# A change to a kernel

A Trainium2 kernel in raw Bass. Each change is traced through the code before it is run; then its result is given, and at the end why.

## The inputs

From the reference program:

~~~python
D_MODEL = 2048
BATCH = 1
SEQ = 256
DEPTH = 2
HEAD_DIM = 128
A_HEADS = 6
A_HALF = HEAD_DIM // 2
A_WIDTH = A_HEADS * HEAD_DIM
B_HEADS = 6
B_WIDTH = B_HEADS * HEAD_DIM
B_Q_RANK = 512
B_KV_RANK = 256
IDX_HEADS = 16
IDX_DIM = 64
TOPK_MAX = 256
C_GROUPS = 4
C_GROUP_DIM = 128
C_WIDTH = C_GROUPS * C_GROUP_DIM
CHUNK = 128
MIX_WIDTH = A_WIDTH + B_WIDTH + C_WIDTH
IN_SIZES = (A_WIDTH, A_WIDTH, A_WIDTH, B_Q_RANK, B_KV_RANK, IDX_DIM, IDX_HEADS, C_WIDTH, C_WIDTH)
IN_COLS = sum(IN_SIZES)
MEM_LEN = 256
X_HEADS = 4
X_DIM = 128
FFN_HIDDEN = ((-(-8 * D_MODEL // 3) + 255) // 256) * 256
REL_BUCKETS = 32
REL_MAX_DIST = 128
REL_HEADS = A_HEADS + B_HEADS
Q_BLOCK = 128
EPS = 1e-6
DEPTH_2 = 1
HEAD_DIM_2 = 64
N_Q_HEADS = D_MODEL // 128
N_KV_HEADS = 4
Q_PER_KV = N_Q_HEADS // N_KV_HEADS
ATTN_W = N_Q_HEADS * HEAD_DIM_2
KV_W = N_KV_HEADS * HEAD_DIM_2
WINDOW = 128
BLOCK = 128
SSM_W = D_MODEL // 2
GROUP = 16
N_GROUPS = SSM_W // GROUP
STATE = 64
NORM_EPS = 1e-6
def setup_inputs(seed=0):
    out = dict(first_inputs(seed))
    for name, value in second_inputs(seed + 1).items():
        if name != "x":
            out[name + "_2"] = value
    return out
def setup_inputs(seed=0):
    import zlib
    import numpy as np
    out = dict(_drawn_inputs(seed))
    spreads = {}
    factors = {'c_ln_g': 2.932,
     'c_ln_b': 6.368,
     'norm_w_2': 8.0,
     'q_norm_w_2': 8.0,
     'k_norm_w_2': 8.0,
     'sinks_2': 8.0,
     'A_re_2': 64.0,
     'A_im_2': 64.0,
     'log_dt_2': 64.0,
     'B_re_2': 64.0,
     'B_im_2': 64.0,
     'C_re_2': 64.0,
     'C_im_2': 64.0,
     'b_glu_2': 53.093}
    for name, (base, spread) in spreads.items():
        noise = np.random.default_rng([zlib.crc32(name.encode()), seed]).standard_normal(out[name].shape)
        drawn = base * np.exp(spread * noise) if base else spread * noise
        out[name] = __import__('jax').numpy.asarray(drawn.astype(out[name].dtype))
    for name, factor in factors.items():
        out[name] = (out[name] * factor).astype(out[name].dtype)
    return out
~~~

## The kernel

This version passes the check below. Parts that the changes do not touch are left out, as marked.

~~~python
import math
from contextlib import ExitStack
import concourse.bass as bass
import numpy as np
from concourse import mybir
F32 = mybir.dt.float32
F32R = mybir.dt.float32r
ALU = mybir.AluOpType
ACT = mybir.ActivationFunctionType
AX = mybir.AxisListType
P = 128
D = 2048
KD = D // P
T = 256
NT = T // P
L = 2
HA, HB, HX = 6, 6, 4
# ... lines 18 to 23 left out
KU = 2
W = 512
SLOTS = 4
# ... lines 27 to 30 left out
        self.name, self.kchunks, self.width, self.form = name, kchunks, width, form
        self.unit, self.index = unit, index
        self.ku = KU * W // width if name in PACKED else KU
        self.units = kchunks // self.ku
        self.parity, self.turn = index % 2, index // 2
        self.end = unit + self.units
        self.blocks = width // P
def plan(specs):
    groups, unit = {}, 0
    for n, (name, kchunks, width, form) in enumerate(specs):
# ... lines 41 to 59 left out
LG, LU = plan(LAYER)
# ... lines 61 to 73 left out
SG, SU = plan(SECOND)
# ... lines 75 to 79 left out
    units = [("unit", g, n) for g in groups for n in range(g.units)]
# ... lines 81 to 100 left out
    for tag, at, pitch, late in (("b", ends["uk1"] + 2, 2.7, (1, 2, 3, 4)),
                                 ("a", ends["va1"] - 2.4, 2, (1, 1.35, 2.35, 3.35))):
# ... lines 103 to 186 left out
    def __init__(self, layer, turn=None):
        self.layer, self.turn = layer, turn
    def n(self, kind, count):
        per, step, before = COUNTS[kind] if isinstance(kind, str) else (kind, 0, 0)
        if self.layer is None:
            return count
        value = self.layer * per + (before + count)
        return value if self.turn is None or not step else self.turn * step + value
# ... lines 195 to 213 left out
def build(nc, stream, x, mem, x_cols, mem_cols, params, rows, post_g, sparams, sinks, onehot, rel, b_rows, c_pack, out,
          toep_scratch, mem_scratch, turn_scratch, map_scratch, b_scratch, u_scratch):
    ctx = ExitStack()
    with ctx:
        place = [nc.sbuf_base + (-nc.sbuf_base) % 512]
        base = place[0]
        ctx.enter_context(nc.sbuf_tensor("arena", [P, (nc.sbuf_usable_end - base) // 4 - 16], F32))
# ... lines 221 to 228 left out
        hi = [sb(f"hi{s}", [P, KU, W], F32R) for s in range(SLOTS)]
        lo = [sb(f"lo{s}", [P, KU, W], F32R) for s in range(SLOTS)]
        h = sb("h", [P, NT, D])
        x_at = place[0]
        xh = sb("xh", [P, KD, T], F32R)
        xl = sb("xl", [P, KD, T], F32R)
# ... lines 235 to 245 left out
        ident = sb("ident", [P, P])
# ... lines 247 to 266 left out
        cq = sb("cq", [P, NT, W])
# ... lines 268 to 281 left out
        qxT = at_offset("qxT", r_at + 8192, [P, HX, T])
# ... lines 283 to 347 left out
        acc = [ctx.enter_context(nc.psum_tensor(f"acc{n}", [P, NT, W], F32)) for n in range(2)]
        tp = [ctx.enter_context(nc.psum_tensor(f"tp{n}", [P, 4, T], F32)) for n in range(2)]
        accC = [a[:, :, :].rearrange("p a (b t) -> p (a b) t", t=T) for a in acc]
        def sem(name):
            return ctx.enter_context(nc.semaphore(name))
        raw_loaded = [sem(f"raw_loaded{s}") for s in range(SLOTS)]
# ... lines 354 to 359 stand in the diff
        tp_read = [sem(f"tp_read{n}") for n in range(2)]
        const_ready = sem("const_ready")
        start_loaded = sem("start_loaded")
# ... lines 363 to 384 left out
        h_quads = sem("h_quads")
# ... lines 386 to 393 left out
        x_pair = sem("x_pair")
        x_half = sem("x_half")
# ... lines 396 to 412 left out
        x_split = sem("x_split")
# ... lines 414 to 474 left out
        pss, prs = small[:, 240:248].rearrange("p (t n) -> p t n", t=NT), small[:, 4:6]
# ... lines 476 to 505 left out
        def take_turn(pe, pos, turn):
            pe.wait_ge(tp_read[turn % 2], pos.n("turn2", turn // 2 + 1))
            return tp[turn % 2]
        def see_turn(eng, pos, turn):
            eng.wait_ge(tp_full, pos.n("turn", turn + 1))
            return tp[turn % 2]
        def after_turn(eng, pos, turn):
            eng.wait_ge(tp_read[turn % 2], pos.n("turn2", turn // 2 + 2))
        def see_group(eng, pos, g):
            eng.wait_ge(unit_used, pos.n("unit", g.end + SLOTS))
            return (accC if g.form == "C" else acc)[g.parity]
        def after_group(eng, pos, g):
            eng.wait_ge(acc_read[g.parity], pos.n("acc", g.turn + 2))
# ... lines 519 to 547 left out
        def _(sp):
# ... lines 549 to 552 left out
            for s in range(SLOTS):
                sp.wait_ge(split_done, s + 1)
                sp.dma_start(flat(raw[s]), stream[s * P:(s + 1) * P, :]).then_inc(raw_loaded[s], 16)
                load_mem(s + 1, max(2, 4 * s), 4 * s + 4)
            with sp.Fori(1, (MU + L * LU + SU) // SLOTS) as i:
                for s in range(SLOTS):
                    sp.wait_ge(split_done, i * SLOTS + (s + 1))
# ... lines 560 to 564 left out
            for t in range(NT):
                if t == 0:
                    sp.wait_ge(out_first, 1)
                else:
                    after_group(sp, Pos(L), SG["out3"])
                sp.dma_start(out[t * P:(t + 1) * P, 3 * W:4 * W], h[:, t, 3 * W:4 * W]).then_inc(out_stored, 16)
# ... lines 571 to 577 stand in the diff
                        pe.wait_ge(acc_read[g.parity], pos.n("acc", g.turn + 1))
                        if also_read is not None:
                            also_read()
                    if unit_ready is not None:
                        unit_ready(n)
                    if quad_ready is not None and n % 2 == 0:
                        quad_ready(n // 2)
                    s = (g.unit + n) % SLOTS
# ... lines 586 to 591 stand in the diff
                            for t in range(NT):
                                o = a[:, t, 0:g.width]
                                ah, al = a_h[:, c, t * P:(t + 1) * P], a_l[:, c, t * P:(t + 1) * P]
                                nc.tensor.matmul(o, ah, high, start=first, stop=False)
                                nc.tensor.matmul(o, ah, low, start=False, stop=False)
                                last = nc.tensor.matmul(o, al, high, start=False, stop=final)
                        else:
                            for b in range(g.blocks):
                                o = a[:, b, :]
                                wh, wl = hi[s][:, k, b * P:(b + 1) * P], lo[s][:, k, b * P:(b + 1) * P]
                                nc.tensor.matmul(o, wh, a_h[:, c, :], start=first and b % 2 == 0, stop=False,
                                                 skip_group_check=True)
                                nc.tensor.matmul(o, wh, a_l[:, c, :], start=False, stop=False, skip_group_check=True)
                                last = nc.tensor.matmul(o, wl, a_h[:, c, :], start=False, stop=final,
                                                        skip_group_check=True)
                    last.then_inc(unit_used, 1)
            def first_unit(pos, g, a_h, a_l):
                s = g.unit % SLOTS
                pe.wait_ge(acc_read[g.parity], pos.n("acc", g.turn + 1))
                pe.wait_ge(hi_done, g.unit + 1)
# ... lines 612 to 617 left out
                pe.wait_ge(split_done, g.unit + 1 + SLOTS)
# ... lines 619 to 622 left out
                last.then_inc(unit_used, 1)
            def last_product(pos, g, a_h, a_l, also_read=None):
# ... lines 625 to 628 left out
                for t in range(NT):
                    for n in range(early, g.units):
                        if n == 0 and t == 0:
                            pe.wait_ge(acc_read[g.parity], pos.n("acc", g.turn + 1))
# ... lines 633 to 635 left out
                        if t == 0:
                            pe.wait_ge(split_done, pos.n("unit", g.unit + n + 1 + SLOTS))
                        for k in range(KU):
                            c = n * KU + k
                            ah, al = a_h[:, c, t * P:(t + 1) * P], a_l[:, c, t * P:(t + 1) * P]
                            nc.tensor.matmul(a[:, t, :], ah, hi[s][:, k, :], start=c == 0, stop=False)
                            nc.tensor.matmul(a[:, t, :], ah, lo[s][:, k, :], start=False, stop=False)
                            last = nc.tensor.matmul(a[:, t, :], al, hi[s][:, k, :], start=False,
                                                    stop=c == g.kchunks - 1)
                        if t == NT - 1:
# ... lines 646 to 651 stand in the diff
                    last = nc.tensor.transpose(o[:, c, t * P:(t + 1) * P], src, ident[:, :])
                if ends:
                    last.then_inc(tp_full, 1)
            def norm(pos, k, tag, turns):
# ... lines 656 to 663 left out
                def quad_ready(q):
                    after_turn(pe, pos, turns[f"{tag}{q}"])
                    if q < 2:
                        transposes(pos, turns[f"{tag}{q + 2}"], part(q + 2, range(NT)))
                return quad_ready
# ... lines 669 to 675 stand in the diff
                def tile(o, q, t):
                    for c in range(4):
                        last = nc.tensor.transpose(o[:, c, t * P:(t + 1) * P],
                                                   h[:, t, (4 * q + c) * P:(4 * q + c + 1) * P], ident[:, :])
                    return last
                def quad(q):
                    o = take_turn(pe, pos, turns[f"{tag}{q}"])
                    for t in range(NT):
                        pe.wait_ge(h_quads, pos.n(24, 8 * k + 2 * q + t + 1))
                        last = tile(o, q, t)
                    last.then_inc(tp_full, 1)
                both = [take_turn(pe, pos, turns[f"{tag}{q}"]) for q in (0, 1)]
# ... lines 688 to 711 stand in the diff
                    if n % 2 == 0:
                        pe.wait_ge(x_half, pos.n(12, n // 2 + 1))
                    else:
                        after_turn(pe, pos, LTP[f"pre{n // 2}"])
                return unit_ready
# ... lines 717 to 723 stand in the diff
                                also_read=squared)
            pe.sem_inc(unit_used, SLOTS)
            pe.wait_ge(const_ready, 1)
            pos = Pos(None)
            def mem_ready(n):
                pe.wait_ge(mem_half, n + 1)
                if n == 2:
                    pe.wait_ge(start_loaded, 32)
                    pe.wait_ge(acc_read[1], 1)
# ... lines 733 to 747 left out
            for n in range(MG["mem_k1"].units):
                product(pos, MG["mem_k1"], xh, xl, only=n, quad_ready=lambda q: pe.wait_ge(mem_split, q + 1))
            product(pos, MG["mem_v1"], xh, xl)
            for layer in range(L):
                pos = Pos(layer)
                ready = raw_norm(pos, 0, "pre", LTP, LG["cq"]) if layer else given_rows(pos)
                for step, *at in MIX:
                    if step == "unit":
                        g, n = at
                        if g is LG["qi0"] and n == 0:
# ... lines 758 to 764 stand in the diff
                            product(pos, g, ckh, ckl, only=n)
                    elif step == "rsb":
                        pe.wait_ge(rs_spread, pos.n(1, 1))
# ... lines 768 to 776 left out
                    elif step == "ix":
# ... lines 778 to 787 left out
                        last.then_inc(tp_full, 1)
                    elif step == "bL":
# ... lines 790 to 795 left out
                        for hh in range(2):
                            hd = 2 * hp + hh
                            last = nc.tensor.matmul(o[:, hh, 0:P * (i + 1)], qbT[:, hd, i * P:(i + 1) * P],
                                                    kbT[:, hd, 0:P * (i + 1)], start=True, stop=True)
                        last.then_inc(tp_full, 1)
                    elif step == "aL":
# ... lines 802 to 812 left out
                        last.then_inc(tp_full, 1)
# ... lines 814 to 818 left out
                    elif step == "bV":
# ... lines 820 to 823 left out
                        for hh in range(2):
                            hd = 2 * hp + hh
# ... lines 826 to 829 left out
                        last.then_inc(tp_full, 1)
                    elif step == "aV":
# ... lines 832 to 838 left out
                        for hh in range(2):
                            hd = 2 * hp + hh
# ... lines 841 to 844 left out
                        last.then_inc(tp_full, 1)
# ... lines 846 to 851 left out
                    elif step == "c":
# ... lines 853 to 857 left out
                                w = PC["c_w"].start + g * P
                                last = nc.tensor.matmul(o[:, g, t * P:(t + 1) * P], cv[:, t, g * P:(g + 1) * P],
                                                        par[:, w:w + P], start=True, stop=True)
# ... lines 861 to 875 stand in the diff
                            last.then_inc(x_logits, 1)
                    last.then_inc(tp_full, 1)
                values = acc[LG["xq"].parity]
                for i in range(NT):
# ... lines 880 to 889 left out
                    last.then_inc(tp_full, 1)
                for i in range(NT):
                    for m in range(2):
                        pe.wait_ge(x_copied, pos.n(4, 2 * i + m + 1))
                        for hd in (2 * m, 2 * m + 1):
                            for b in range(NT):
# ... lines 896 to 903 stand in the diff
                    pe.wait_ge(gated, pos.n("gated", j + 1))
                    transposes(pos, LTP[f"h{j}"], [(c, t, hm[j % 2][:, t, c * P:(c + 1) * P])
                                                   for c in range(4) for t in range(NT)])
                def down(pos, j):
                    after_turn(pe, pos, LTP[f"h{j}"])
                    for n in range(4):
                        if n == 3 and j == NJ - 2:
                            across(pos, NJ - 1)
                        product(pos, LG[f"down{j}_{n}"], hTh, hTl)
                def hidden(pos, j):
                    product(pos, LG[f"gate{j}"], xh, xl)
# ... lines 915 to 921 stand in the diff
                        hidden(Pos(layer, turn), j)
                for j in (NJ - 2, NJ - 1):
                    hidden(pos, j)
                after_turn(pe, pos, LTP[f"h{NJ - 1}"])
                for n in range(3):
                    product(pos, LG[f"down{NJ - 1}_{n}"], h2h, h2l)
# ... lines 928 to 934 stand in the diff
                transposes(pos, STP[f"rsb{t}"], [(0, 0, rs_wide2[:, t, :])])
            product(pos, SG["kv"], xh, xl)
            for step, *at in SMIX:
                if step == "unit":
# ... lines 939 to 952 left out
                elif step == "wL":
# ... lines 954 to 964 left out
                    last.then_inc(tp_full, 1)
# ... lines 966 to 970 left out
                elif step == "wV":
# ... lines 972 to 982 left out
                    last.then_inc(tp_full, 1)
                elif step == "inputs":
# ... lines 985 to 991 left out
                    last.then_inc(tp_full, 1)
                elif step == "outputs":
# ... lines 994 to 1002 left out
                    last.then_inc(tp_full, 1)
            for n in range(2):
                product(pos, SG[f"glub{n}"], ysh, ysl,
                        quad_ready=None if n else lambda q: pe.wait_ge(ys_split, q + 1))
# ... lines 1007 to 1011 left out
            for n in range(4):
                product(pos, SG[f"sp{n}"], prh, prl,
                        quad_ready=None if n else lambda q: pe.wait_ge(glu_split, q + 1))
# ... lines 1015 to 1029 left out
            def ahead(self, pos, g, limit=LU + SLOTS):
                while self.next < min(g.end + self.LEAD, limit):
                    self.split(pos, self.next)
                    self.next += 1
# ... lines 1034 to 1040 left out
        def _(act):
            def split(pos, u):
                s = u % SLOTS
                act.wait_ge(raw_loaded[s], pos.n("raw", 16 * (u // SLOTS + 1)))
                act.wait_ge(unit_used, pos.n("unit", u + 1))
                w = width_of(pos, u)
                nc.scalar.activation(hi[s][:, :, 0:w], raw[s][:, :, 0:w], ACT.Copy).then_inc(hi_done, 1)
            units = Splitter(split)
            def copy_group(pos, g, out, func=ACT.Copy):
                units.ahead(pos, g)
                a = see_group(act, pos, g)
                a = a[:, 0:g.blocks, :] if g.form == "C" else a[:, :, 0:g.width]
                nc.scalar.activation(out, a, func).then_inc(acc_read[g.parity], 1)
            def scaled_group(pos, g, out, func=ACT.Copy):
# ... lines 1055 to 1058 left out
                last.then_inc(acc_read[g.parity], 1)
# ... lines 1060 to 1074 left out
            def norm(pos, k, tag, turns, gain, src, g):
                squares_in(pos, src, k)
                across_high(pos, tag, turns, gain, g)
            def raw_norm(pos, k, tag, turns, gain, g):
# ... lines 1079 to 1089 stand in the diff
                    a = acc[g.parity]
                    if n == 3:
                        units.before(pos, g, g.units + (not added) - units.LEAD, LU + SLOTS)
# ... lines 1093 to 1138 left out
            for q in range(4):
                if q:
                    units.before(pos, MG["mem_k0"], (-3, -2, -1, 1)[q], MU)
                if q == 3:
                    act.wait_ge(toep_full, 1)
                    nc.scalar.activation(toep[:, :], acc[1][0:12, 0, 0:TOEP], ACT.Copy).then_inc(toep_copied, 1)
# ... lines 1145 to 1173 left out
            for q in range(4):
# ... lines 1175 to 1177 left out
                act.wait_ge(unit_used, g.unit + 2 * q + 2 + SLOTS)
# ... lines 1179 to 1181 left out
            def mem_values(l):
# ... lines 1183 to 1189 left out
                last.then_inc(acc_read[g.parity], 1)
# ... lines 1191 to 1209 left out
            for q in range(4):
                g = MG["mem_v1"]
                units.before(pos, g, 2 * q + 1, MU + SLOTS)
                act.wait_ge(unit_used, g.unit + 2 * q + 2 + SLOTS)
                for c in range(4 * q, 4 * q + 4):
                    last = nc.scalar.activation(xh[:, c, :], xT[:, c, :], ACT.Copy, scale=pcol("mix_pre_g", c))
                    if c % 2:
                        last.then_inc(x_pair, 1)
# ... lines 1218 to 1224 left out
            for layer in range(L):
# ... lines 1226 to 1234 left out
                for step, *at in MIX:
# ... lines 1236 to 1321 left out
                    elif step == "mix":
# ... lines 1323 to 1328 left out
                            act.wait_ge(gated_c, pos.n(1, 1))
                        act.wait_ge(unit_used, pos.n("unit", LG["cu"].unit + 2 * s + 2 + SLOTS))
                        nc.scalar.activation(xh[:, 4 * s:4 * s + 4, :], mixT[:, 4 * n:4 * n + 4, :], ACT.Copy)\
# ... lines 1332 to 1339 stand in the diff
                        act.wait_ge(x_max, pos.n(4, 2 * i + m + 1))
                        o = tp[LTP[f"xL{i}"] % 2]
                        for hd in (2 * m, 2 * m + 1):
                            last = nc.scalar.activation(xe[i][:, hd, :], o[:, hd, :], ACT.Exp, scale=rsx[:, i:i + 1],
# ... lines 1344 to 1364 left out
                def gate(pos, j):
# ... lines 1366 to 1374 left out
                    last.then_inc(acc_read[g.parity], 1)
# ... lines 1376 to 1461 left out
            def ahead(name):
                units.ahead(pos, SG[name], SU)
            def read_out(name, out, func=ACT.Copy):
# ... lines 1465 to 1467 left out
                nc.scalar.activation(out, a[:, :, :], func).then_inc(acc_read[g.parity], 1)
            def scaled_out(name, out, func=ACT.Copy):
# ... lines 1470 to 1474 left out
                last.then_inc(acc_read[g.parity], 1)
# ... lines 1476 to 1484 left out
            def mix_high(q):
                o = see_turn(act, pos, STP[f"mix{q}"])
                nc.scalar.activation(xh[:, 4 * q:4 * q + 4, :], o[:, :, :], ACT.Copy).then_inc(mix_hi, 1)
# ... lines 1488 to 1606 left out
            for n in range(2):
# ... lines 1608 to 1615 left out
                last.then_inc(acc_read[g.parity], 1)
# ... lines 1617 to 1629 left out
        def _(dve):
            def split(pos, u):
                s = u % SLOTS
                dve.wait_ge(hi_done, pos.n("unit", u + 1))
                w = width_of(pos, u)
                nc.vector.tensor_tensor(lo[s][:, :, 0:w], raw[s][:, :, 0:w], hi[s][:, :, 0:w].bitcast(F32),
                                        ALU.subtract).then_inc(split_done, 1)
            units = Splitter(split)
            def norm(pos, k, tag, turns, gain, src, g, keep=None):
# ... lines 1639 to 1643 left out
                for q in range(4):
                    if q >= 2:
                        units.before(pos, g, 2 * q - 4, g.end)
                    dve.wait_ge(x_hi, pos.n("hi", HIS.get(f"{tag}{q}", q) + 1))
# ... lines 1648 to 1653 left out
                    last.then_inc(tp_read[turns[f"{tag}{q}"] % 2], 1)
            def gains(n):
                return gpost[:, n * W:(n + 1) * W].unsqueeze(1).to_broadcast([P, NT, W])
            def branch_out(pos, k, groups, add=False):
# ... lines 1658 to 1662 left out
                for n, g in enumerate(groups):
# ... lines 1664 to 1679 left out
                    if not add and n < 3:
                        nc.vector.tensor_tensor(part[:, 1, :], a[:, 1, :], row_gain, ALU.mult).then_inc(y_taken, 1)
                        dve.wait_ge(first_squares, pos.n(6, 3 * k + n + 1))
                        nc.vector.tensor_tensor(part[:, 0, :], a[:, 0, :], row_gain, ALU.mult)\
                          .then_inc(acc_read[g.parity], 1)
                    elif not add:
                        dve.wait_ge(out_squares, pos.n(15, 5 * k + 4))
# ... lines 1687 to 1693 stand in the diff
                    elif n < 2:
                        nc.vector.tensor_tensor(part, part, a[:, :, :], ALU.add).then_inc(acc_read[g.parity], 1)
                        dve.wait_ge(out_squares, pos.n(15, 5 * k + n + 1))
                        nc.vector.tensor_tensor(part, part, gains(n), ALU.mult)
                    elif n == 2:
                        nc.vector.tensor_tensor(part[:, 0, :], part[:, 0, :], a[:, 0, :], ALU.add).then_inc(y_third, 1)
                        nc.vector.tensor_tensor(part[:, 1, :], part[:, 1, :], a[:, 1, :], ALU.add)\
                          .then_inc(acc_read[g.parity], 1)
                    else:
                        nc.vector.tensor_tensor(part[:, 0, :], part[:, 0, :], a[:, 0, :], ALU.add).then_inc(y_half, 1)
                        first_sums()
                        units.before(pos, g, g.units - units.LEAD, LU + SLOTS)
                        see_group(dve, pos, g)
# ... lines 1707 to 1719 stand in the diff
                if q == 3 and add:
                    nc.vector.tensor_tensor(y[:, :, cols], y[:, :, cols], gains(q), ALU.mult)
                if add:
                    dve.drain()
                for t in range(NT):
# ... lines 1725 to 1744 stand in the diff
            def maxima(k, src, heads, S, scale):
                nc.vector.tensor_reduce(mx[k % 2][:, 0:heads], src, AX.X, ALU.max)
                dve.drain()
                nc.vector.tensor_scalar(nmx[k % 2][:, 0:heads], mx[k % 2][:, 0:heads], -scale, None, ALU.mult)\
                  .then_inc(max_ready, 1)
            dve.sem_inc(split_done, SLOTS)
            for n in range(2):
                dve.sem_inc(acc_read[n], 1)
# ... lines 1753 to 1768 left out
            def mem_keys(l):
                g = MG[f"mem_k{l}"]
                a = see_group(dve, pos, g)
                nc.vector.tensor_tensor(memkv[:, l, 0, :].rearrange("p (b t) -> p b t", t=T), a[:, :, :],
                                        rsb[:, :].unsqueeze(1).to_broadcast([P, 4, T]), ALU.mult)\
                  .then_inc(acc_read[g.parity], 1)
# ... lines 1775 to 1839 left out
            for q in range(4):
                units.before(pos, MG["mem_v1"], 2 * q + 1, MU + SLOTS)
                for c in range(4):
                    if c % 2 == 0:
                        dve.wait_ge(x_pair, 2 * q + c // 2 + 1)
# ... lines 1845 to 1847 left out
                    if c == 1:
                        last.then_inc(x_half, 1)
                last.then_inc(tp_read[LTP[f"pre{q}"] % 2], 1)
            dve.wait_ge(x_loaded, 32)
            dve.sem_inc(h_quads, 8)
            units.next -= MU
            for layer in range(L):
# ... lines 1855 to 1867 left out
                for step, *at in MIX:
# ... lines 1869 to 1880 left out
                    elif step == "out" and at[0] in ("qk0", "qk1", "qk2"):
# ... lines 1882 to 1888 left out
                        last.then_inc(acc_read[g.parity], 1)
# ... lines 1890 to 1898 left out
                    elif step == "bq":
                        dve.wait_ge(x_hi, pos.n("hi", HIS["bq"] + 1))
# ... lines 1901 to 1905 left out
                    elif step == "bkv":
                        dve.wait_ge(x_hi, pos.n("hi", HIS["bkv"] + 1))
# ... lines 1908 to 2034 left out
                    elif step == "out" and at[0] == "cu":
                        a = see_group(dve, pos, LG["cu"])
                        nc.vector.tensor_tensor(lg[0][:, :, :], a[:, :, :], rsb[:, :].unsqueeze(1).to_broadcast([P, 4, T]),
                                                ALU.mult).then_inc(acc_read[LG["cu"].parity], 1)
# ... lines 2039 to 2043 left out
                    elif step == "mix":
# ... lines 2045 to 2049 left out
                        nc.vector.tensor_tensor(xl[:, 4 * s:4 * s + 4, :], mixT[:, 4 * n:4 * n + 4, :],
                                                xh[:, 4 * s:4 * s + 4, :].bitcast(F32), ALU.subtract)\
                          .then_inc(mix_split, 1)
                branch_out(pos, 0, [LG[f"wo{n}"] for n in range(4)])
                raw_norm(pos, 1, "xpre", LTP, lambda c: pcol("x_pre_g", c), LG["xq"])
# ... lines 2055 to 2060 stand in the diff
                        dve.wait_ge(x_logits, pos.n(2, i + 1))
                    else:
                        see_turn(dve, pos, LTP[f"xL{i}"])
# ... lines 2064 to 2088 left out
                for i in range(NT):
                    dve.wait_ge(x_hi, pos.n("hi", HIS[f"xV{i}"] + 1))
                    nc.vector.tensor_tensor(cql[:, :, i * P:(i + 1) * P],
                                            acc[LG["xq"].parity][:, i, :].rearrange("p (a b) -> p a b", b=P),
                                            cqh[:, :, i * P:(i + 1) * P].bitcast(F32), ALU.subtract).then_inc(x_split, 1)
                branch_out(pos, 1, [LG[f"xo{n}"] for n in range(4)])
                raw_norm(pos, 2, "fpre", LTP, lambda c: pcol("f_pre_g", c), LG["gate0"])
                def across(pos, j):
                    dve.wait_ge(x_hi, pos.n("hi", HIS[f"h{j}"] + 1))
# ... lines 2098 to 2101 left out
                def gate(pos, j):
# ... lines 2103 to 2112 left out
                    last.then_inc(acc_read[g.parity], 1)
                    dve.drain().then_inc(gated, 1)
                def down(pos, j):
                    for n in range(4):
# ... lines 2117 to 2126 left out
                        nc.vector.tensor_tensor(y[:, :, n * W:(n + 1) * W], y[:, :, n * W:(n + 1) * W], a[:, :, :],
                                                ALU.add).then_inc(acc_read[g.parity], 1)
# ... lines 2129 to 2191 left out
            def ahead(name):
                units.ahead(pos, SG[name], SU)
# ... lines 2194 to 2213 left out
            def by_rows(name, out):
                g = SG[name]
                a = see_group(dve, pos, g)
                return nc.vector.tensor_tensor(out, a[:, :, :], rsb2[:, :].unsqueeze(1).to_broadcast([P, 4, T]),
                                               ALU.mult).then_inc(acc_read[g.parity], 1)
# ... lines 2219 to 2251 left out
            for step, *at in SMIX:
# ... lines 2253 to 2272 left out
                elif step == "out":
# ... lines 2274 to 2284 left out
                    elif name in ("ap0", "ap1", "ap2", "ap3"):
# ... lines 2286 to 2288 left out
                        nc.vector.tensor_tensor(y[:, :, n * W:(n + 1) * W], sgr[:, :, :], a[:, :, :], ALU.mult)\
                          .then_inc(acc_read[g.parity], 1)
# ... lines 2291 to 2367 left out
            for n in range(2):
# ... lines 2369 to 2377 left out
                last.then_inc(acc_read[g.parity], 1)
# ... lines 2379 to 2391 left out
            for n in range(4):
# ... lines 2393 to 2400 left out
                nc.vector.tensor_tensor(gate, gate, a[:, :, :], ALU.mult).then_inc(acc_read[g.parity], 1)
# ... lines 2402 to 2407 left out
            for n in range(3):
# ... lines 2409 to 2412 left out
                nc.vector.tensor_tensor(part, part, a[:, :, :], ALU.add).then_inc(acc_read[g.parity], 1)
# ... lines 2414 to 2582 left out
def layer_params(a, l):
    lam_init = 0.8 - 0.6 * math.exp(-0.3 * l)
    ones = np.ones((P, 1), np.float32)
    cols = {"mix_pre_g": columns(a["mix_pre_g"][l]),
# ... lines 2587 to 2596 left out
def second_blocks(a):
# ... lines 2598 to 2603 left out
    for n in range(4):
        cols = slice(n * W, (n + 1) * W)
# ... lines 2606 to 2609 left out
def second_params(a):
    state = lambda v: np.asarray(v).reshape(32, P).T
    cols = {"norm_w": columns(a["norm_w_2"]), "mem_g": columns(a["mem_g"]), "q_w": np.tile(a["q_norm_w_2"], 2)[:, None],
# ... lines 2613 to 2666 left out
~~~

## The check

Each version is built for the chip and then run in the instruction-level simulator with its race detector on. The run must end, and the outputs must be finite and agree with the reference within bounds. A version can fail by a data race, a semaphore race, a deadlock, NaN or inf, wrong values, a read of memory that it has not written, or a refusal by the build. The simulator fills memory that was never written with NaN and refuses most reads of bytes that still belong to an earlier tile. The race detector takes semaphore waits and drains, with what follows from them, as order. Queue order serves between TensorE's matmuls and transposes, except in the row-tile case below; on another engine it does not order a compute instruction's write after an earlier compute instruction's read, whatever the distance. It also counts as data races, when nothing orders them, two engines on one PSUM bank and 32-partition quadrant, reads included; two matmuls from different row tiles of one tiling mode into one bank and quadrant; and two Pool instructions in which different Q7 cores both read or both write the same 16 partitions, the cores being counted from each operand's start partition. A wait on an engine's compute instruction covers its earlier compute instructions. Most reads of SBUF or PSUM bytes last written under another tensor's name are refused, padding included.

## Change 1, to the kernel above

~~~diff
--- before.py
+++ after.py
@@ -354,6 +354,12 @@
         hi_done = sem("hi_done")
         split_done = sem("split_done")
         out_first = sem("out_first")
+        h_first = sem("h_first")
+        tp_first = sem("tp_first")
+        x_first = sem("x_first")
+        x_low_first = sem("x_low_first")
+        q_first = sem("q_first")
+        q_second = sem("q_second")
         unit_used = sem("unit_used")
         acc_read = [sem(f"acc_read{n}") for n in range(2)]
         tp_full = sem("tp_full")
@@ -571,7 +577,8 @@
             sp.wait_ge(out_stored, 80)
         @block.tensor
         def _(pe):
-            def product(pos, g, a_h, a_l, only=None, quad_ready=None, unit_ready=None, also_read=None):
+            def product(pos, g, a_h, a_l, only=None, quad_ready=None, unit_ready=None, also_read=None,
+                        chunk_ready=None):
                 a = (accC if g.form == "C" else acc)[g.parity]
                 for n in range(g.units) if only is None else (only,):
                     if n == 0:
@@ -586,6 +593,8 @@
                     pe.wait_ge(split_done, pos.n("unit", g.unit + n + 1 + SLOTS))
                     for k in range(g.ku):
                         c = n * g.ku + k
+                        if chunk_ready is not None:
+                            chunk_ready(c)
                         first, final = c == 0, c == g.kchunks - 1
                         high, low = part_of(hi[s], g, k), part_of(lo[s], g, k)
                         if g.form == "T":
@@ -646,6 +655,23 @@
                             last.then_inc(unit_used, 1)
                     if t == 0:
                         last.then_inc(first_tile, 1)
+            def tile_product(pos, g, a_h, a_l, tile_ready):
+                pe.wait_ge(acc_read[g.parity], pos.n("acc", g.turn + 1))
+                for t in range(NT):
+                    tile_ready(t)
+                    for n in range(g.units):
+                        s = (g.unit + n) % SLOTS
+                        if t == 0:
+                            pe.wait_ge(split_done, pos.n("unit", g.unit + n + 1 + SLOTS))
+                        for k in range(KU):
+                            c = n * KU + k
+                            o = acc[g.parity][:, t, :]
+                            ah, al = a_h[:, c, t * P:(t + 1) * P], a_l[:, c, t * P:(t + 1) * P]
+                            nc.tensor.matmul(o, ah, hi[s][:, k, :], start=c == 0, stop=False)
+                            nc.tensor.matmul(o, ah, lo[s][:, k, :], start=False, stop=False)
+                            last = nc.tensor.matmul(o, al, hi[s][:, k, :], start=False, stop=c == g.kchunks - 1)
+                        if t == NT - 1:
+                            last.then_inc(unit_used, 1)
             def transposes(pos, turn, blocks, begins=True, ends=True):
                 o = take_turn(pe, pos, turn) if begins else tp[turn % 2]
                 for c, t, src in blocks:
@@ -669,7 +695,7 @@
             def stay_warm(into, src, n):
                 for _ in range(n):
                     nc.tensor.matmul(acc[into][:, 0, :], src[:, 0, 0:P], src[:, 0:2, :], start=True, stop=True)
-            FILL_IN = {0: (6, 3, 4), 1: (1, 4, 4), 2: (3, 3, 4)}
+            FILL_IN = {0: (6, 3, 3), 1: (1, 4, 3), 2: (3, 3, 3)}
             def raw_norm(pos, k, tag, turns, g):
                 src = cqh if k else h2h
                 before, between, behind = FILL_IN[k]
@@ -688,24 +714,39 @@
                 pe.wait_ge(acc_read[g.parity], pos.n("acc", g.turn + 1))
                 if k:
                     pe.wait_ge(out_squares, pos.n(15, 5 * (k - 1) + 3))
-                for t in range(NT):
-                    stay_warm(g.parity, src, (before, between)[t])
-                    for q in (0, 1):
-                        pe.wait_ge(h_quads, pos.n(24, 8 * k + 2 * t + q + 1))
-                        last = tile(both[q], q, t)
-                        if t == NT - 1:
-                            last.then_inc(tp_full, 1)
+                stay_warm(g.parity, src, before)
+                for q in (0, 1):
+                    pe.wait_ge(h_quads, pos.n(24, 8 * k + q + 1))
+                    tile(both[q], q, 0)
+                stay_warm(g.parity, src, between)
+                pe.wait_ge(h_first, pos.n(3, k))
+                for c in range(4):
+                    if c == 2:
+                        pe.wait_ge(h_quads, pos.n(24, 8 * k + 3))
+                    last = nc.tensor.transpose(both[0][:, c, P:2 * P], h[:, 1, c * P:(c + 1) * P], ident[:, :])
+                    if c == 1:
+                        last.then_inc(tp_first, 1)
+                last.then_inc(tp_full, 1)
                 def unit_ready(n):
                     q = n // 2
                     if n == 0:
                         stay_warm(g.parity, src, behind)
-                    if n % 2 == 0:
+                        pe.wait_ge(x_low_first, pos.n(3, k))
+                    elif n % 2 == 0:
                         pe.wait_ge(x_half, pos.n(12, 4 * k + q + 1))
                     else:
+                        if n == 1:
+                            pe.wait_ge(h_quads, pos.n(24, 8 * k + 4))
+                            tile(both[1], 1, 1).then_inc(tp_full, 1)
                         after_turn(pe, pos, turns[f"{tag}{q}"])
                         if q < 2:
                             quad(q + 2)
                 return unit_ready
+            def second_chunk(pos, k):
+                def chunk_ready(c):
+                    if c == 1:
+                        pe.wait_ge(x_half, pos.n(12, 4 * k + 1))
+                return chunk_ready
             def given_rows(pos):
                 pe.sem_inc(tp_full, 4)
                 def unit_ready(n):
@@ -717,7 +758,9 @@
             def branch_products(pos, k, tag, a_h, a_l, quad_ready=None):
                 for n in range(4):
                     squared = None if n < 2 else (lambda: pe.wait_ge(out_squares, pos.n(15, 5 * k + n - 1)))
-                    if n == 3:
+                    if n == 0 and k == 1:
+                        tile_product(pos, LG["xo0"], a_h, a_l, lambda t: pe.wait_ge(x_split, pos.n(2, t + 1)))
+                    elif n == 3:
                         last_product(pos, LG[f"{tag}{n}"], a_h, a_l, also_read=squared)
                     else:
                         product(pos, LG[f"{tag}{n}"], a_h, a_l, quad_ready=None if n else quad_ready,
@@ -758,7 +801,8 @@
                             after_turn(pe, pos, LTP["bq"])
                             after_turn(pe, pos, LTP["bkv"])
                         if g.kchunks == KD:
-                            product(pos, g, xh, xl, only=n, unit_ready=ready if g is LG["cq"] else None)
+                            product(pos, g, xh, xl, only=n, unit_ready=ready if g is LG["cq"] else None,
+                                    chunk_ready=second_chunk(pos, 0) if g is LG["cq"] else None)
                         elif g.kchunks == 4:
                             product(pos, g, cqh, cql, only=n)
                         else:
@@ -861,15 +905,18 @@
                         last.then_inc(tp_full, 1)
                 branch_products(pos, 0, "wo", xh, xl, lambda q: pe.wait_ge(mix_split, pos.n(4, q + 1)))
                 ready = raw_norm(pos, 1, "xpre", LTP, LG["xq"])
-                product(pos, LG["xq"], xh, xl, unit_ready=ready)
+                product(pos, LG["xq"], xh, xl, unit_ready=ready, chunk_ready=second_chunk(pos, 1))
                 free = LG["xo0"]
                 pe.wait_ge(acc_read[free.parity], pos.n("acc", free.turn + 1))
-                stay_warm(free.parity, xl, 4)
-                after_group(pe, pos, LG["xq"])
+                stay_warm(free.parity, xl, 3)
                 pe.wait_ge(memkv_loaded, pos.n(32, 32))
                 for i in range(NT):
                     o = take_turn(pe, pos, LTP[f"xL{i}"])
                     for hd in range(HX):
+                        if i == 0 and hd == 0:
+                            pe.wait_ge(q_first, pos.n(1, 1))
+                        elif i == 0 and hd == 2:
+                            pe.wait_ge(q_second, pos.n(1, 1))
                         last = nc.tensor.matmul(o[:, hd, :], qxT[:, hd, i * P:(i + 1) * P], kmT[:, hd, :],
                                                 start=True, stop=True)
                         if hd == 1:
@@ -896,8 +943,6 @@
                                 last = nc.tensor.matmul(values[:, i, hd * P:(hd + 1) * P], vm[:, b, hd * P:(hd + 1) * P],
                                                         xz[i][:, hd, b * P:(b + 1) * P], start=b == 0, stop=b == 1)
                     last.then_inc(x_values, 1)
-                stay_warm(free.parity, xl, 5)
-                pe.wait_ge(x_split, pos.n(2, 2))
                 branch_products(pos, 1, "xo", cqh, cql)
                 ready = raw_norm(pos, 2, "fpre", LTP, LG["gate0"])
                 def across(pos, j):
@@ -915,7 +960,7 @@
                     across(pos, j - 1)
                     product(pos, LG[f"up{j}"], xh, xl)
                     down(pos, j - 1)
-                product(pos, LG["gate0"], xh, xl, unit_ready=ready)
+                product(pos, LG["gate0"], xh, xl, unit_ready=ready, chunk_ready=second_chunk(pos, 2))
                 product(pos, LG["up0"], xh, xl)
                 with pe.Fori(0, (NJ - 1) // 2 - 1) as turn:
                     for j in (1, 2):
@@ -928,7 +973,7 @@
                 last_product(pos, LG[f"down{NJ - 1}_3"], h2h, h2l)
             pos = Pos(L)
             ready = raw_norm(pos, 0, "norm", STP, SG["q0"])
-            product(pos, SG["q0"], xh, xl, unit_ready=ready)
+            product(pos, SG["q0"], xh, xl, unit_ready=ready, chunk_ready=second_chunk(pos, 0))
             product(pos, SG["q1"], xh, xl)
             pe.wait_ge(rs_spread, pos.n(1, 1))
             for t in range(NT):
@@ -1079,11 +1124,17 @@
                 for q in range(4):
                     if q:
                         units.before(pos, g, 2 * q - 2, g.end)
-                    o = see_turn(act, pos, turns[f"{tag}{q}"])
+                    o = tp[turns[f"{tag}{q}"] % 2]
                     for c in range(4):
+                        if q == 0 and c == 0:
+                            act.wait_ge(tp_first, pos.n(3, k))
+                        elif c == (2 if q == 0 else 0):
+                            see_turn(act, pos, turns[f"{tag}{q}"])
                         last = nc.scalar.activation(xh[:, 4 * q + c, :], o[:, c, :], ACT.Copy, scale=gain(4 * q + c))
                         if c % 2:
                             last.then_inc(x_pair, 1)
+                        elif q == 0 and c == 0:
+                            last.then_inc(x_first, 1)
                 squares_in(pos, h, k)
             def squares_out(pos, branch, groups, added=False):
                 for n, g in enumerate(groups):
@@ -1332,8 +1383,11 @@
                           .then_inc(mix_hi, 1)
                 squares_out(pos, 0, [LG[f"wo{n}"] for n in range(4)])
                 raw_norm(pos, 1, "xpre", LTP, lambda c: pcol("x_pre_g", c), LG["xq"])
-                copy_group(pos, LG["xq"], qxT[:, :, :])
-                act.drain()
+                units.ahead(pos, LG["xq"])
+                a = see_group(act, pos, LG["xq"])
+                nc.scalar.activation(qxT[:, 0:2, :], a[:, 0:2, :], ACT.Copy).then_inc(q_first, 1)
+                act.wait_ge(q_second, pos.n(1, 1))
+                act.drain().then_inc(acc_read[LG["xq"].parity], 1)
                 nc.scalar.activation(small[:, 252:253], small[:, 253:254], ACT.Exp)
                 for i in range(NT):
                     for m in range(2):
@@ -1687,7 +1741,7 @@
                         nc.vector.tensor_tensor(part[:, 0, :], a[:, 0, :], row_gain, ALU.mult)
                         dve.drain()
                         dve.wait_ge(out_roots, pos.n(6, 2 * k + 1))
-                        add_tile(0)
+                        add_first_tile()
                         dve.wait_ge(out_squares, pos.n(15, 5 * k + 5))
                         nc.vector.tensor_tensor(part[:, 1, :], a[:, 1, :], row_gain, ALU.mult)\
                           .then_inc(acc_read[g.parity], 1)
@@ -1707,13 +1761,13 @@
                         nc.vector.tensor_tensor(part[:, 1, :], part[:, 1, :], a[:, 1, :], ALU.add).then_inc(y_half, 1)
                         dve.drain().then_inc(acc_read[g.parity], 1)
                         dve.wait_ge(out_roots, pos.n(6, 2 * k + 1))
-                        add_tile(0)
+                        add_first_tile()
                 dve.drain()
                 dve.wait_ge(out_roots, pos.n(6, 2 * k + 2))
-            def add_tile(t):
+            def add_first_tile():
                 for q in (0, 1):
                     cols = slice(q * W, (q + 1) * W)
-                    nc.vector.scalar_tensor_tensor(h[:, t, cols], y[:, t, cols], prs[:, t:t + 1], h[:, t, cols],
+                    nc.vector.scalar_tensor_tensor(h[:, 0, cols], y[:, 0, cols], prs[:, 0:1], h[:, 0, cols],
                                                    ALU.mult, ALU.add).then_inc(h_quads, 1)
             def add_quad(q, add=False):
                 cols = slice(q * W, (q + 1) * W)
@@ -1725,20 +1779,32 @@
                     nc.vector.scalar_tensor_tensor(h[:, t, cols], y[:, t, cols], prs[:, t:t + 1], h[:, t, cols],
                                                    ALU.mult, ALU.add).then_inc(h_quads, 1)
             def raw_norm(pos, k, tag, turns, gain, g, add=False):
-                add_tile(1)
-                if add:
-                    late = y[:, :, 2 * W:3 * W]
-                    nc.vector.tensor_tensor(late, late, gains(2), ALU.mult)
+                for n in range(2):
+                    cols = slice(n * W // 2, (n + 1) * W // 2)
+                    nc.vector.scalar_tensor_tensor(h[:, 1, cols], y[:, 1, cols], prs[:, 1:2], h[:, 1, cols],
+                                                   ALU.mult, ALU.add).then_inc((h_first, h_quads)[n], 1)
                 for q in range(4):
                     o = tp[turns[f"{tag}{q}"] % 2]
                     for c in range(4):
-                        if c % 2 == 0:
+                        if q == 0 and c == 2:
+                            nc.vector.scalar_tensor_tensor(h[:, 1, W:2 * W], y[:, 1, W:2 * W], prs[:, 1:2],
+                                                           h[:, 1, W:2 * W], ALU.mult, ALU.add).then_inc(h_quads, 1)
+                        if q == 0 and c == 0:
+                            dve.wait_ge(x_first, pos.n(3, k))
+                        elif q == 0 and c == 1:
+                            dve.wait_ge(x_pair, pos.n(24, 8 * k + 1))
+                        elif c % 2 == 0:
                             dve.wait_ge(x_pair, pos.n(24, 8 * k + 2 * q + c // 2 + 1))
                         last = nc.vector.scalar_tensor_tensor(xl[:, 4 * q + c, :], o[:, c, :], gain(4 * q + c),
                                                               xh[:, 4 * q + c, :].bitcast(F32), ALU.mult, ALU.subtract)
                         if c == 1:
                             last.then_inc(x_half, 1)
+                        elif q == 0 and c == 0:
+                            last.then_inc(x_low_first, 1)
                     last.then_inc(tp_read[turns[f"{tag}{q}"] % 2], 1)
+                    if q == 0 and add:
+                        late = y[:, :, 2 * W:3 * W]
+                        nc.vector.tensor_tensor(late, late, gains(2), ALU.mult)
                     if q < 2:
                         add_quad(q + 2, add)
                     units.before(pos, g, 2 * q, g.end)
@@ -2055,6 +2121,8 @@
                 units.ahead(pos, LG["xq"])
                 dve.wait_ge(in_roots, pos.n("norm", 2 * NT))
                 nc.vector.tensor_scalar(rsx, rs, SCALE_B, None, ALU.mult)
+                a = see_group(dve, pos, LG["xq"])
+                nc.vector.tensor_copy(qxT[:, 2:4, :], a[:, 2:4, :]).then_inc(q_second, 1)
                 dve.drain()
                 def x_maxima(i, m):
                     if m == 0:
~~~

### Trace

1. The hunks, in order.
- Six new semaphores: `h_first`, `tp_first`, `x_first`, `x_low_first`, `q_first`, `q_second`.
- `product` gains a `chunk_ready(c)` hook before each chunk's matmuls.
- New `tile_product`: tile-outer matmuls into `acc[g.parity][:, t, :]`, with `split_done` and `unit_used`.
- `FILL_IN`: fewer warm-up matmuls.
- PE `raw_norm`: quad 0 tile 1 is split at `c == 2` (`h_first`, `tp_first`); quad 1 tile 1 moves to unit 1; unit 0 is gated by `x_low_first`; `second_chunk` waits on `x_half`.
- `branch_products`: `xo0` goes through `tile_product` on `x_split`.
- Four `product` calls pass `second_chunk`.
- `after_group(pe, pos, LG["xq"])` is replaced by waits on `q_first` and `q_second`; the `x_split` wait and one `stay_warm` go.
- ACT `raw_norm`: chunk 0 starts on `tp_first` and increments `x_first`.
- ACT copies only `qxT[:, 0:2, :]`; `acc_read` moves to its drain.
- DVE: `add_first_tile`; `h[:, 1, 0:2 * W]` is added in three pieces; chunk 0 starts on `x_first`; `late` moves; DVE copies `qxT[:, 2:4, :]`.

2. PSUM banks. `acc` is two tensors of `[P, 2, 512]` fp32, 4096 bytes per partition each. `tp` is two of `[P, 4, 256]` fp32, also 4096 bytes each. The sum is 16384 bytes. The Trainium skill, PSUM — Partial Sum Buffer, gives 8 banks of 2 KiB per partition, so the four tensors fill PSUM and each sits on two whole banks. In `tp[n]`, chunk `c` covers bytes `1024c` to `1024c + 1023`. Chunks 0 and 1 share the first bank; chunks 2 and 3 share the second. All 128 partitions are touched, so every quadrant counts.

3. Do the new counts match? `pos.n(3, k)` is `3*layer + k`. Layer 0 uses `given_rows` on PE in place of `k = 0`, so the calls run layer 0 `k = 1` (value 1), `k = 2` (2), layer 1 `k = 0, 1, 2` (3, 4, 5), and `Pos(L)` `k = 0` (6). Each call increments `h_first`, `tp_first`, `x_first` and `x_low_first` once, so call number and wait value agree. `q_first` and `q_second` use `pos.n(1, 1)`: 1, then 2, one increment per layer.

4. `h_quads` per call: `add_first_tile` gives 1 and 2, the second half of `h[:, 1, 0:W]` gives 3, `h[:, 1, W:2 * W]` gives 4, two `add_quad` calls give 5 to 8. At layer 0, `k = 1`, PE needs 9, 10, then 11 before columns 256 to 511, then 12 before `tile(both[1], 1, 1)`, and `quad(2)` needs 13 and 14. With the initial `dve.sem_inc(h_quads, 8)` these name the right writes. The stride of 24 per layer holds.

5. PE against ACT on `both[0]`. PE increments `tp_first` on the transpose of `c == 1`, tile 1. That covers the earlier tile 0 transposes of all four chunks. ACT then reads chunks 0 and 1, the first bank, while PE writes chunks 2 and 3, the second bank. ACT reaches chunk 2 only through `see_turn`, after `tp_full` on the `c == 3` transpose. The banks stay disjoint here.

6. ACT against DVE on `both[0]`, first call (layer 0, `k = 1`, `q = 0`).
- ACT `c = 0`: `act.wait_ge(tp_first, 1)`, reads `o[:, 0, :]`, `last.then_inc(x_first, 1)`.
- ACT `c = 1`: neither branch of the `if` applies, so no wait; it reads `o[:, 1, :]` and increments `x_pair`.
- DVE `c = 0`: `dve.wait_ge(x_first, pos.n(3, k))`, then `scalar_tensor_tensor(xl[:, 0, :], o[:, 0, :], ...)` reads `o[:, 0, :]`.
- DVE `c = 1`: `dve.wait_ge(x_pair, 9)`.

Is DVE's read of chunk 0 ordered with ACT's read of chunk 1? The `x_first` increment comes from ACT's `c = 0` instruction and covers only that one and earlier ones. The `x_pair` wait stands after DVE's chunk 0 read. ACT has no wait on `x_low_first`; only PE waits on it. Before the change DVE waited on `x_pair` at `c == 0`, so it entered the first bank after ACT had left it. Now both engines read bytes 0 to 2047 of one `tp` tensor, one bank, with nothing between them. The same PSUM page states that a ScalarE read and a VectorE read of one bank and quadrant collide even at disjoint columns, and the check counts this as a data race. The pair is unordered on every call.

7. Deadlock in the reordered turns? `tp_full` is still incremented in the order quad 0, quad 1, quad 2, quad 3. Quad 1 now needs PE to finish unit 0, which needs `x_low_first`, `x_half` at `c == 1`, and `split_done`. DVE produces the first two inside `q == 0`, depending only on quad 0. `h_quads` value 12 is issued at DVE `c == 2`, before its `x_pair` wait. ACT's `units.before(pos, g, 0, g.end)` precedes `see_turn` for `q = 1`. The body of `before` and `LEAD` are left out. The printed lines form no cycle.

8. Unit 0 operands. Chunk 0 reads `xh[:, 0]` and `xl[:, 0]` after `x_low_first`, which follows `x_first`. Chunk 1 follows `x_half` value `12*layer + 4k + 1`. In layer 0 with `given_rows`, `second_chunk(pos, 0)` repeats the wait for value 1 already met at unit 0. ACT's earlier overwrite of `xh[:, 0]` follows `tp_first`, which covers the PE matmuls that read the old contents.

9. The `qxT` split. `accC` views `acc` as `[P, 4, 256]`, so `a[:, 0:2, :]` is one bank and `a[:, 2:4, :]` the other: ACT and DVE are apart. DVE may read PSUM and write fp32 to SBUF. PE reads heads 0 and 1 after `q_first`, heads 2 and 3 after `q_second`. The later PE writes to `values = acc[LG["xq"].parity]` follow both waits, which replace `after_group`. `acc_read` still gets one increment, after `act.wait_ge(q_second, ...)` and the drain. What else aliases `r_at + 8192` is left out.

10. `tile_product` for `xo0`. `cqh` holds four chunks, so two units with `KU = 2`, both resident in 4 slots. Each tile has its own bank and `start=c == 0`. `unit_used` rises twice, in tile 1. Tile `t` reads `cql[:, :, t*P:(t+1)*P]` after `x_split` value `t + 1`. `xo1` then overwrites `values` after value 2, which follows DVE's last read of it. The removed wait is covered.

11. The moved `late` multiply is followed by `add_quad(2, add)`, whose `dve.drain()` orders it before the reads of `y[:, t, 2W:3W]`.

12. Weighing. The counts agree, no cycle shows, and the PE accesses are separated by bank. The one fault found is step 6: DVE's read of `o[:, 0, :]` and ACT's read of `o[:, 1, :]` in one bank, unordered on every schedule, first met at the `xpre` norm of layer 0. It comes before the `qxT` and `xo0` changes run. The run should stop with a data race, a PSUM bank conflict.

Verdict before the run: it fails with a data race (chance of passing: 6 in 100).

### Result

The version failed with a data race.

~~~text
PsumBankConflict: PSUM bank conflict (core 0): DVE READ(tp1) and the earlier Activation READ(tp1) both use PSUM bank 6, partitions 0-31, and nothing orders them: the earlier instruction is Activation instruction #338 and engine DVE is only synchronized with Activation instructions through #337.
Prior Instruction I-15073 : ACT Activation out=[dt.float32r@xh_62_set+256:[[4096, 128], [1, 256]]] in=[dt.float32@tp1_set+256:[[1024, 128], [1, 256]], 0, dt.float32@par_66_set+17:[[569, 128], [1, 1]], 0] func=ActivationFunctionType.Copy  update:S[x_pair]++1
Current Instruction I-19482 : DVE TensorScalarPtr wait:S[x_first]>=1 out=[dt.float32r@xl_63_set:[[4096, 128], [1, 256]]] in=[dt.float32@tp1_set:[[1024, 128], [1, 256]], dt.float32@par_66_set+16:[[569, 128], [1, 1]], dt.float32@xh_62_set:[[4096, 128], [1, 256]]] op0=AluOpType.mult reverse0=False op1=AluOpType.subtract reverse1=False apply_transpose=False is_tensor_scalar_addr=False is_scalar_tensor_tensor=True is_tensor_tensor_scan=False negate_second_output=False  update:S[x_low_first]++1
~~~

## Trying a fix

Step 6 found it: Activation instruction #338 is chunk 1's read (`tp1_set+256`), the DVE instruction is chunk 0's under `x_first>=1`, and bank 6 holds both. Waiting on `x_low_first` before ACT's chunk 1 separates them and keeps the early chunk 0, unlike restoring DVE's `x_pair` wait.

~~~diff
--- before.py
+++ after.py
@@ -1129,4 +1129,6 @@
                         if q == 0 and c == 0:
                             act.wait_ge(tp_first, pos.n(3, k))
+                        elif q == 0 and c == 1:
+                            act.wait_ge(x_low_first, pos.n(3, k))
                         elif c == (2 if q == 0 else 0):
                             see_turn(act, pos, turns[f"{tag}{q}"])
~~~

The first bank now passes from ACT's chunk 0 to DVE's chunk 0, then ACT's chunk 1 and, by `x_pair`, DVE's chunk 1. `x_low_first` rises once per call, so `pos.n(3, k)` fits; DVE's chunk 0 needs only `x_first`, so no cycle arises. The later `qxT` and `xo0` changes have not yet been reached; their printed waits look sufficient, but aliases in left-out lines remain a risk. Chance of passing: 83 in 100.

The patched version passed the check.

The pass bears out the forecast: with ACT's chunk 1 held on `x_low_first`, the race is gone and the `qxT` and `xo0` changes ran through without another fault; the patched version was not run on a chip. This cures the fault. It gives up the overlap of ACT's chunk 1 with DVE's chunk 0, which was the collision itself. For `q` above 0, `x_pair` already covers both chunks of a bank.

## Why change 1 failed

The deciding rule is in the Trainium skill, PSUM — Partial Sum Buffer: two engines on one bank and 32-partition quadrant at the same time collide, read against read and disjoint columns included. Before the change, `if c % 2 == 0: dve.wait_ge(x_pair, ...)` let DVE into a bank only after ACT's odd chunk, its last read there.

A chip would be at risk: that page reports `PSUM_COLLISION` and wrong data for overlapping ScalarE and VectorE reads (not run here).

The trace in hindsight. The verdict before the run was right. Step 6 decided it and holds: it named the exact pair and the first call. Step 10's remark that value 2 follows DVE's last read of `values` holds: the increment sits on that read itself, `.then_inc(x_split, 1)`, and comes when it completes. The counts of steps 3 and 4 recount correctly. Step 7 rested on the left-out `before` and `LEAD`, step 9 on the unseen aliases of `qxT`, and step 10 took two units and the parity of `xo1` from left-out lines. The patched version keeps all that code, and its pass settles those doubts in the simulator.

To carry over. When a change lets a second engine start on a PSUM tile after a finer-grained signal, map each slice to its 2 KiB bank and 32-partition quadrants, and check that the first engine's every access to a bank and quadrant that the second engine also uses, reads included, is ordered before or after the second engine's.
